# A change to a kernel

A Trainium2 kernel in Tile. Each change is traced through the code before it is run; then its result is given, and at the end why.

## The inputs

From the reference program:

~~~python
D_MODEL = 1024
BATCH = 1
SEQ = 512
DEPTH = 1
CTX_LEN = 256
GRID_W = 64
D_FOURIER = D_MODEL // 2
FOURIER_GROUPS = 4
FOURIER_GROUP_DIM = D_FOURIER // FOURIER_GROUPS
D_REC = D_MODEL - D_FOURIER
REC_HEADS = 4
REC_HEAD_DIM = D_REC // REC_HEADS
CHUNK = 64
SUB_CHUNK = 16
N_EXPERTS = 16
EC_CAPACITY_FACTOR = 2
D_EXPERT = 2816
NORM_EPS = 1e-6
D_IN = D_FOURIER + 5 * D_REC
N_ADA = 6
kernel_name = "hybrid_fnet_hgrn2_ec_moe_dit"
_drawn_inputs = setup_inputs
def setup_inputs(seed: int = 0) -> dict:
    key = jax.random.key(seed)
    ks = jax.random.split(key, 20)
    nrm = lambda k, shape, s: jax.random.normal(k, shape, jnp.float32) * s
    D = D_MODEL
    return {
        "x": nrm(ks[0], (BATCH, SEQ, D), 1.0),
        "c": nrm(ks[1], (BATCH, D), 1.0),
        "ctx": nrm(ks[2], (BATCH, CTX_LEN, D), 1.0),
        "c_ctx": nrm(ks[3], (D,), 1.0),
        "w_ada": nrm(ks[4], (DEPTH, D, N_ADA * D), 0.5 * D ** -0.5),
        "b_ada": nrm(ks[5], (DEPTH, N_ADA * D), 0.01),
        "g_mix": 1.0 + nrm(ks[6], (DEPTH, D), 0.02),
        "w_in": nrm(ks[7], (DEPTH, D, D_IN), D ** -0.5),
        "w_fourier": nrm(ks[8], (DEPTH, FOURIER_GROUPS, FOURIER_GROUP_DIM, FOURIER_GROUP_DIM), FOURIER_GROUP_DIM ** -0.5),
        "lb_logits": nrm(ks[9], (DEPTH + 1, 2, D_REC), 0.5),
        "g_rec": 1.0 + nrm(ks[10], (DEPTH, D_REC), 0.02),
        "w_out": nrm(ks[11], (DEPTH, D, D), D ** -0.5),
        "g_ffn": 1.0 + nrm(ks[12], (DEPTH, D), 0.02),
        "w_router": nrm(ks[13], (DEPTH, D, N_EXPERTS), D ** -0.5),
        "w_exp_gate": nrm(ks[14], (DEPTH, N_EXPERTS, D, D_EXPERT), D ** -0.5),
        "w_exp_up": nrm(ks[15], (DEPTH, N_EXPERTS, D, D_EXPERT), D ** -0.5),
        "w_exp_down": nrm(ks[16], (DEPTH, N_EXPERTS, D_EXPERT, D), D_EXPERT ** -0.5),
        "g_final": 1.0 + nrm(ks[17], (D,), 0.02),
    }
def setup_inputs(seed=0):
    import zlib
    import numpy as np
    out = dict(_drawn_inputs(seed))
    spreads = {}
    factors = {'ctx': 8.0,
     'c_ctx': 8.0,
     'b_ada': 5.599,
     'g_mix': 8.0,
     'lb_logits': 8.0,
     'g_rec': 8.0,
     'g_ffn': 8.0,
     'g_final': 2.871}
    for name, (base, spread) in spreads.items():
        noise = np.random.default_rng([zlib.crc32(name.encode()), seed]).standard_normal(out[name].shape)
        drawn = base * np.exp(spread * noise) if base else spread * noise
        out[name] = __import__('jax').numpy.asarray(drawn.astype(out[name].dtype))
    for name, factor in factors.items():
        out[name] = (out[name] * factor).astype(out[name].dtype)
    return out
~~~

## The kernel

This version passes the check below. Parts that the changes do not touch are left out, as marked.

~~~python
from contextlib import ExitStack
import numpy as np
import concourse.bass as bass
from concourse import mybir
from concourse._compat import with_exitstack
from concourse.masks import make_identity
F32 = mybir.dt.float32
F32R = mybir.dt.float32r
BF16 = mybir.dt.bfloat16
I32 = mybir.dt.int32
AF = mybir.ActivationFunctionType
ALU = mybir.AluOpType
AX = mybir.AxisListType
PSUM = bass.MemoryType.PSUM
P = 128
S = 512
CT = 256
D = 1024
NK = D // P
NH = 4
NE = 16
CAP = 64
DE = 2816
HALF = DE // 2
EPS = 1e-6
NROW = HALF // P
NSLOT_L = 7
NSLOT_R = 6
ADA_AT = (1, 4)
ADA_END = 5
TURN_AT = (6, 7)
CTX_NORM = (2, 0)
CTX_TURN = ((2, 4), (3, 0), (3, 1), (3, 3))
CTX_MOD = ((3, 0), (3, 1), (3, 3), (3, 4))
WARM = (44, 0, 4, 0, 0, 6, 12)
TURN = 3.0
TURN1 = 1.3
INIT_AT = 4
CTXF = 3
C_COND = 0
C_BADA = 16
C_GMIX = 64
C_GFFN = 72
C_GREC = 80
C_LB = 84
C_GFIN = 100
C_VEC = 108
C_WR = 0
C_WF = 128
C_MAT = 640
K_CC = 0
K_SC = 128
K_MASK = 256
K_IOTA = 448
K_TRI = 512
K_ALL = 640
NPOS = S // 2 + 1
NEV = S // 4 + 1
def raw(ap, offset, dims):
    return bass.AP(ap.tensor, ap.offset + offset, [list(ap.ap[0])] + [list(d) for d in dims])
@with_exitstack
def hybrid_kernel(ctx: ExitStack, tc, x, ctxt, small, const, pos, w_ada, b_ada, w_in, w_out,
                  wg, wu, wd, out):
    nc = tc.nc
    nv, ns, ng, nt = nc.vector, nc.scalar, nc.gpsimd, nc.tensor
    ALL = slice(None)
    EN = mybir.EngineType
    front = ExitStack()
    ps = ctx.enter_context(tc.tile_pool(name="ps", bufs=1, space=PSUM))
    NB = {"acc": 4, "c": 2, "m": 1, "z": 1}
    def bank(tag, name):
        return ps.tile([P, 512], F32, tag=tag, bufs=NB[tag], name=name)
    pz = ctx.enter_context(tc.tile_pool(name="pz", bufs=1, side="left"))
    pk = tc.alloc_tile_pool(name="pk", bufs=1, side="left")
    p1b = tc.alloc_tile_pool(name="p1b", bufs=1, side="left")
    wst = tc.alloc_tile_pool(name="wst", bufs=1, side="right")
    hl = tc.alloc_tile_pool(name="hl", bufs=1, side="right")
    pc = tc.alloc_tile_pool(name="pc", bufs=1, side="left")
    sm = hl.tile([P, C_VEC], F32, name="sm")
    ns.dma_start(sm, small[:, :C_VEC])
    smm = hl.tile([P, C_MAT], F32, name="smm")
    cst = hl.tile([P, K_ALL], F32, name="cst")
    ident = pz.tile([P, P], F32, name="ident")
    make_identity(nc, ident)
    ones = pz.tile([P, 32], F32, name="ones")
    ng.memset(ones, 1.0)
    mhalf = pz.tile([P, 8], F32, name="mhalf")
    ng.memset(mhalf, -0.5)
    gt2b = pz.tile([P, 512], F32, name="gt2b")
    mask = cst[:, K_MASK:K_MASK + 192].rearrange("p (l t) -> p l t", l=6).bitcast(I32)
    one = ones[:, 0:1]
    def rms_scale(r_out, ss, n, width):
        nv.tensor_scalar(r_out, ss, 1.0 / width, EPS, op0=ALU.mult, op1=ALU.add)
        ng.tensor_tensor(r_out, r_out, mhalf[:, :n], op=ALU.pow)
    xlat = pk.tile([P, 4, D], F32, tag="rows", name="xlat")
    xctx = p1b.tile([P, 2, D], F32, tag="u", name="xctx")
    RB, SB = 4, 4
    def raw_tile(name):
        return wst.tile([P, 2, 512], F32, tag="raw", bufs=RB, name=name)
    def load_seg(col, kk, name):
        w = raw_tile(name)
        nc.sync.dma_start(w, w_in[kk * 256:(kk + 1) * 256, col:col + 512]
                          .rearrange("(a p) f -> p a f", p=P))
        return w
    def split_tile(w, name, low=None):
        wh = wst.tile([P, 2, 512], F32R, tag="wh", bufs=SB, name=f"{name}h")
        wl = wst.tile([P, 2, 512], F32R, tag="wl", bufs=SB, name=f"{name}l")
        ns.copy(wh, w)
        (low or nv).tensor_tensor(wl, w, wh.bitcast(F32), op=ALU.subtract)
        return wh, wl
    def mm3(o, a, b, start, stop):
        nt.matmul(o, lhsT=a[0], rhs=b[0], start=start, stop=False)
        nt.matmul(o, lhsT=a[1], rhs=b[0], start=False, stop=False)
        nt.matmul(o, lhsT=a[0], rhs=b[1], start=False, stop=stop)
    def pick(pair, sl):
        return (pair[0][sl], pair[1][sl])
# ... lines 117 to 119 left out
    lb = pz.tile([P, 2, NH], F32, name="lb")
    omlb = pz.tile([P, 2, NH], F32, name="omlb")
    lbt = pz.tile([P, 2, 8], F32, name="lbt")
    lbm = pz.tile([P, 8], F32, name="lbm")
    cs = hl.tile([P, NK, 32], F32, name="cs")
    ng.memset(cs, 0.0)
    cond = sm[:, C_COND:C_COND + 16].rearrange("p (k r) -> p k r", r=2)
    csig = pz.tile([P, NK, 2], F32, name="csig")
    bada = sm[:, C_BADA:C_BADA + 48]
    def ada_mm(acc, k, j, w, n):
        nt.matmul(acc[32 * j:32 * j + 32, :n], lhsT=cs[:, k, :], rhs=w,
                  start=(k == 0), stop=(k == NK - 1), tile_position=(0, 32 * j))
    a1 = pz.tile([P, 2, NK], F32, name="a1")
    sh1 = pz.tile([P, 2, NK], F32, name="sh1")
    class AdaFirst:
        def __init__(self, n):
            self.n = n
            if n % 2 == 0:
                w = p1b.tile([P, 2, 4, 256], F32, tag="v", name=f"adaw{n}_v")
                self.w = [w[:, 0], w[:, 1]] + [pc.tile([P, 4, 256], F32, tag=f"fctx{d}", name=f"adaw{n}_{d}")
                                               for d in range(2)]
            else:
                self.w = [wst.tile([P, 4, 256], F32, tag="wh" if t % 2 else "wl", bufs=SB, name=f"adaw{n}_{t}")
                          for t in range(4)]
            for t in range(4):
                h, a = divmod(t, 2)
                c0 = a * D + n * 256
                for half in range(2):
                    k0 = 4 * half + 2 * h
                    nc.sync.dma_start(self.w[2 * a + half][:, 2 * h:2 * h + 2],
                                      w_ada[k0 * P:(k0 + 2) * P, c0:c0 + 256].rearrange("(b p) d -> p b d", p=P))
        def part(self, t):
            if t == 0:
                self.acc = bank("m" if self.n == 0 else "z", f"adaA{self.n}")
            for b in range(2):
                for j in range(4):
                    k = 2 * t + b + 4 * (j % 2)
                    nt.matmul(self.acc[32 * j:32 * j + 32, :256], lhsT=cs[:, k, :],
                              rhs=self.w[j][:, 2 * t + b, :],
                              start=(t == 0 and b == 0), stop=(t == 1 and b == 1), tile_position=(0, 32 * j))
        def finish(self):
            n = self.n
            hs = slice(2 * n, 2 * n + 2)
            row = pc.tile([P, 256], F32, tag="gcc", bufs=2, name=f"adar{n}")
            nv.tensor_copy(row, self.acc[:, :256])
            tp = bank("m", f"adaT{n}")
            for i in range(2):
                nt.matmul(tp[:, 4 * i:4 * i + 4], lhsT=row[:, i * P:(i + 1) * P],
                          rhs=sel.rearrange("p a r -> p (a r)"), start=True, stop=True)
            src = raw(tp[:], 0, [[1, 2], [2, 2], [4, 2]])
            t = pc.tile([P, 2, 2], F32, tag="adat", bufs=2, name=f"adat{n}")
            nv.tensor_tensor(t, src[:, :, 1], bada[:, 8 + 2 * n:10 + 2 * n][:, None].to_broadcast([P, 2, 2]),
                             op=ALU.add)
            nv.scalar_tensor_tensor(a1[:, :, hs], t, 1.0,
                                    sm[:, C_GMIX:C_GMIX + 8][:, None, hs].to_broadcast([P, 2, 2]),
                                    op0=ALU.add, op1=ALU.mult)
            nv.tensor_tensor(sh1[:, :, hs], src[:, :, 0], bada[:, hs][:, None].to_broadcast([P, 2, 2]),
                             op=ALU.add)
    fq = p1b.tile([P, NH, 3, S], F32, tag="fq", name="xT_")
    xT = fq.rearrange("p h a s -> p (h a s)").rearrange("p (k n) -> p k n", n=S + CT)
    ssq = pz.tile([P, 6], F32, name="ssq")
    rr = pz.tile([P, 6], F32, name="rr")
    def norm_rows(i, rows):
        junk = p1b.tile([P, D], F32, tag="gg", name=f"junk{i}")
        ns.activation(junk, rows, AF.Square, accum_out=ssq[:, i:i + 1])
        rms_scale(rr[:, i:i + 1], ssq[:, i:i + 1], 1, D)
        nv.tensor_scalar(rows, rows, rr[:, i:i + 1], None, op0=ALU.mult)
    def turn_lat(tp, k, i):
        nt.transpose(tp[:, i * P:(i + 1) * P], xlat[:, i, k * P:(k + 1) * P], ident)
    def evict_lat(tp, k):
        (ns.copy if k % 2 else nv.tensor_copy)(xT[:, k, :S], tp)
    def turn_ctx(k):
        tp = bank("c", f"xTc{k}")
        for a in range(2):
            for i in range(2):
                nt.transpose(tp[:, (2 * a + i) * P:(2 * a + i + 1) * P],
                             xctx[:, i, (k + a) * P:(k + a + 1) * P], ident)
        (ns.copy if k % 4 else nv.tensor_copy)(xT[:, k:k + 2, S:], tp.rearrange("p (a n) -> p a n", a=2))
    hlA = hl.tile([P, 2, 4, S], F32R, name="hlA")
    hl2 = tc.alloc_tile_pool(name="hl2", bufs=1, side="right")
    hlB = hl2.tile([P, 2, 4, S], F32R, name="hlB")
    def lat(k, sl=ALL):
        t = hlB if k < 4 else hlA
        return (t[:, 0, k % 4, sl], t[:, 1, k % 4, sl])
    hctx = (pc.tile([P, NK, CT], F32R, name="hctx_h"), pc.tile([P, NK, CT], F32R, name="hctx_l"))
    CTX_LOW = lambda k: ng if k % 2 else nv
    mods = pc.tile([P, 4, S], F32, tag="adaacc", name="mods")
    def modulate(k, r, between=None):
        src = xT[:, k, :S] if r == 0 else xT[:, k, S:]
        hi, lo = lat(k) if r == 0 else pick(hctx, (ALL, k))
        ns.activation(hi, src, AF.Identity, bias=sh1[:, r, k:k + 1], scale=a1[:, r, k:k + 1])
        m = mods[:, k % 4, :S if r == 0 else CT]
        nv.tensor_scalar(m, src, a1[:, r, k:k + 1], sh1[:, r, k:k + 1], op0=ALU.mult, op1=ALU.add)
        if between:
            between()
        (nv if r == 0 else CTX_LOW(k)).tensor_tensor(lo, m, hi.bitcast(F32), op=ALU.subtract)
    class Segment:
        def __init__(self, name, col, rows, with_ctx, low=None):
            self.name, self.col, self.rows, self.with_ctx = name, col, rows, with_ctx
            self.al, self.low = None, low
            self.loaded = {}
            self.parts = {}
            self.ahead, self.follow = False, None
        def split(self, kk, a, high=None, low=None):
            if kk not in self.loaded:
                self.load(kk)
            if a == 0:
                self.parts[kk] = [wst.tile([P, 2, 512], F32R, tag=t, bufs=SB, name=f"{self.name}{kk}{t}")
                                  for t in ("wh", "wl")]
            w, (wh, wl) = self.loaded[kk], self.parts[kk]
            (high or ns.copy)(wh[:, a], w[:, a])
            if low:
                low.tensor_tensor(wl[:, a], w[:, a], wh[:, a].bitcast(F32), op=ALU.subtract)
                return
            ng.tensor_tensor(wl[:, a], w[:, a], wh[:, a].bitcast(F32), op=ALU.subtract)
        def load(self, kk):
            self.loaded[kk] = load_seg(self.col, kk, f"{self.name}{kk}r")
        def units(self, kk):
            if self.al is None:
                self.al = [bank("acc", f"{self.name}_l{i}") for i in range(4)]
                self.ac = [bank("c", f"{self.name}_c{i}") for i in range(2)] if self.with_ctx else []
            if kk in self.parts:
                w2 = self.parts.pop(kk)
            else:
                if kk not in self.loaded:
                    self.load(kk)
                w2 = split_tile(self.loaded.pop(kk), f"{self.name}{kk}", self.low)
            for a in range(2):
                k = 2 * kk + a
                if self.ahead and kk + 1 < 4:
                    self.split(kk + 1, a)
                elif self.ahead and self.follow:
                    self.follow.split(0, a)
                st, sp = k == 0, k == NK - 1
                w = pick(w2, (ALL, a))
                for i in range(4):
                    cb = slice(i * P, (i + 1) * P)
                    if self.rows:
                        mm3(self.al[i], lat(k, cb), w, st, sp)
                    else:
                        mm3(self.al[i], pick(w, (ALL, cb)), lat(k), st, sp)
                    yield
                if self.with_ctx and self.rows:
                    for i in range(2):
                        mm3(self.ac[i], pick(hctx, (ALL, k, slice(i * P, (i + 1) * P))), w, st, sp)
                        yield
                elif self.with_ctx:
                    for i in range(4):
                        cb = slice(i * P, (i + 1) * P)
                        mm3(self.ac[i // 2][:, (i % 2) * CT:(i % 2 + 1) * CT],
                            pick(w, (ALL, cb)), pick(hctx, (ALL, k)),
                            st and i % 2 == 0, sp and i % 2 == 1)
                        if i % 2:
                            yield
        def step(self, kk):
            for _ in self.units(kk):
                pass
    class AdaGroup:
        def __init__(self, g):
            self.g, self.acc = g, None
        def step(self, k):
            g = self.g
            if self.acc is None:
                self.acc = pc.tile([P, 2, D], F32, tag="adaacc", name=f"adaacc{g}")
            w = (adabuf[0][:, 0:2], adabuf[0][:, 2:4], adabuf[1])[k % 3]
            nc.sync.dma_start(w, w_ada[k * P:(k + 1) * P, g * 2048:(g + 1) * 2048]
                              .rearrange("p (a d) -> p a d", a=2))
            for a in range(2):
                if k == 0:
                    nv.tensor_scalar(self.acc[:, a], w[:, a], cs[:, k, :1], None, op0=ALU.mult)
                else:
                    nv.scalar_tensor_tensor(self.acc[:, a], w[:, a], cs[:, k, :1], self.acc[:, a],
                                            op0=ALU.mult, op1=ALU.add)
        def finish(self):
            g = self.g
            brow = pc.tile([P, 512], F32, tag="gcc", bufs=2, name=f"brow{g}")
            ng.memset(brow, 0.0)
            for j in range(4):
                c0 = g * 2048 + j * 512
                ng.dma_start(brow[32 * j:32 * j + 1, :], b_ada[:, c0:c0 + 512])
            row = pc.tile([P, 512], F32, tag="gcc", bufs=2, name=f"adag{g}")
            acc = bank("z", f"ada{g}")
            for j in range(4):
                nt.matmul(acc[32 * j:32 * j + 32], lhsT=ones, rhs=self.acc[:, j // 2, (j % 2) * 512:(j % 2 + 1) * 512],
                          start=True, stop=True, tile_position=(0, 32 * j))
            nv.tensor_tensor(row, acc, brow, op=ALU.add)
            tp = bank("m", f"adagT{g}")
            for i in range(4):
                nt.transpose(tp[:, i * P:(i + 1) * P], row[:, i * P:(i + 1) * P], ident)
            return row, raw(tp[:], 0, [[32, 4], [P, 4]])
    sq = Segment("q", 512, False, False)
    sff = Segment("ff", 1536, False, True, ng)
    sfb = Segment("fb", 2048, False, True, ng)
    sv = Segment("v", 1024, True, True, ng)
    sg = Segment("g", 2560, False, False, ng)
    su = Segment("u", 0, False, False, ng)
    sel = pz.tile([P, 2, 2], F32, name="sel")
    idv = ident.rearrange("p (a b r) -> p a b r", a=2, b=2)
# ... lines 318 to 321 left out
    def active(n):
        for _ in range(n):
            nt.transpose(idle[:, :P], ident, ident)
# ... lines 325 to 329 left out
    for kk in range(2):
        sq.load(kk)
    tps = [bank("acc", f"xTp{k}") for k in range(4)]
    for i in range(4):
        norm_rows(i, xlat[:, i, :])
# ... lines 335 to 373 left out
        for m, _ in enumerate(sq.units(n)):
# ... lines 375 to 395 left out
    fq = p1b.tile([P, NH, 3, S], F32, tag="fq", name="fq")
# ... lines 397 to 399 left out
    v_all = p1b.tile([P, 4, 512], F32, tag="v", name="v")
    v_lat = [v_all[:, i] for i in range(4)]
    s0 = p1b.tile([P, 2, NH, P], F32, name="s0")
    v_ctx = [pc.tile([P, 512], F32, name=f"vc{i}") for i in range(2)]
    fctx = [pc.tile([P, NH, CT], F32, tag=f"fctx{d}", name=f"fctx{d}") for d in range(2)]
    def gates_ctx(d, seg):
        for b in range(2):
            hs = slice(2 * b, 2 * b + 2)
            ns.activation(fctx[d][:, hs, :], seg.ac[b].rearrange("p (h n) -> p h n", h=2), AF.Sigmoid)
            for i in (2 * b, 2 * b + 1):
                nv.tensor_scalar(fctx[d][:, i, :], fctx[d][:, i, :], omlb[:, d, i:i + 1],
                                 lb[:, d, i:i + 1], op0=ALU.mult, op1=ALU.add)
    def gates_lat(d, seg, i):
        ns.activation(fq[:, i, d, :], seg.al[i], AF.Sigmoid)
        nv.tensor_scalar(fq[:, i, d, :], fq[:, i, d, :], omlb[:, d, i:i + 1], lb[:, d, i:i + 1],
                         op0=ALU.mult, op1=ALU.add)
    zero = pc.tile([P, CT], F32, name="zero")
    ng.memset(zero, 0.0)
    def ctx_states(d):
        gs = []
        for b in range(2):
            g = pc.tile([P, 2, CT], F32, tag="gcc", bufs=2, name=f"gcc{d}_{b}")
            ng.memset(g[:, :, CT - 1:CT] if d == 0 else g[:, :, 0:1], 1.0)
            for a in range(2):
                f = fctx[d][:, 2 * b + a, :]
                o, i_ = (g[:, a, CT - 2::-1], f[:, CT - 1:0:-1]) if d == 0 else (g[:, a, 1:], f[:, :CT - 1])
                nv.tensor_tensor_scan(o, i_, zero[:, :CT - 1], 1.0, ALU.mult, ALU.add)
            nv.scalar_tensor_tensor(g, fctx[d][:, 2 * b:2 * b + 2, :], -1.0, g, op0=ALU.add, op1=ALU.mult)
            gs.append(g)
        yield
        for b in range(2):
            tp = bank("m", f"kcT{d}_{b}")
            for a in range(2):
                for n in range(2):
                    nt.transpose(tp[:, (2 * a + n) * P:(2 * a + n + 1) * P], gs[b][:, a, n * P:(n + 1) * P], ident)
            kt = pc.tile([P, 4, P], F32, tag="kct", name=f"kct{d}_{b}")
            ns.copy(kt.rearrange("p a b -> p (a b)"), tp)
            yield
            so = bank("z", f"s0p{d}_{b}")
            for a in range(2):
                h = 2 * b + a
                for n in range(2):
                    nt.matmul(so[:, a * P:(a + 1) * P], lhsT=kt[:, 2 * a + n, :],
                              rhs=v_ctx[n][:, h * P:(h + 1) * P], start=(n == 0), stop=(n == 1))
            ns.activation(s0[:, d, 2 * b:2 * b + 2, :], so[:, :2 * P].rearrange("p (a e) -> p a e", a=2),
                          AF.Copy, scale=-1.0)
            yield
    adabuf = (pk.tile([P, 4, D], F32, tag="rows", name="adabuf0"),
              p1b.tile([P, 2, D], F32, tag="gg", name="adabuf1"))
    ag1, ag2 = AdaGroup(1), AdaGroup(2)
    for kk in range(4):
        sv.step(kk)
        ag1.step(2 * kk)
        ag1.step(2 * kk + 1)
    for i in range(4):
        ns.copy(v_lat[i], sv.al[i])
    for i in range(2):
        ns.copy(v_ctx[i], sv.ac[i])
    gt1b = hl.tile([P, D], F32, name="gt1b")
    arow1, atp = ag1.finish()
    sh2 = pz.tile([P, NK], F32, name="sh2")
    nv.tensor_copy(sh2.rearrange("p (j i) -> p j i", j=2), atp[:, 2:4, :])
    for j in range(2):
        src = arow1[32 * j:32 * j + 1, :]
        ns.dma_start(gt1b[:, j * 512:(j + 1) * 512],
                     bass.AP(src.tensor, src.offset, [list(src.ap[0]), [0, P], [1, 512]]))
    for kk in range(4):
        sff.step(kk)
        ag2.step(2 * kk)
        ag2.step(2 * kk + 1)
    gates_ctx(0, sff)
    for i in range(NH):
        gates_lat(0, sff, i)
    arow2, atp = ag2.finish()
    a2 = pz.tile([P, NK], F32, name="a2")
    nv.scalar_tensor_tensor(a2.rearrange("p (j i) -> p j i", j=2), atp[:, 0:2, :], 1.0,
                            sm[:, C_GFFN:C_GFFN + 8].rearrange("p (j i) -> p j i", j=2),
                            op0=ALU.add, op1=ALU.mult)
    for j in range(2):
        src = arow2[64 + 32 * j:65 + 32 * j, :]
        ns.dma_start(gt2b[64 * j:64 * j + 64, :],
                     bass.AP(src.tensor, src.offset, [list(src.ap[0]), [0, 64], [1, 512]]))
    cst0 = ctx_states(0)
    next(cst0)
    for kk in range(4):
        for n, _ in enumerate(sfb.units(kk)):
            if kk > 0 and n % 8 == 4:
                next(cst0, None)
    for _ in cst0:
        pass
    for i in range(2):
        gates_lat(1, sfb, i)
    gates_ctx(1, sfb)
    for i in range(2, NH):
        gates_lat(1, sfb, i)
    class Filler:
        def __init__(self):
            self.q = []
            self.due = []
            self.new = []
        def add(self, name, gen):
            self.q.append((name, gen))
        def post(self, fn):
            self.new.append(fn)
        def flush(self):
            for fn in self.due:
                fn()
            self.due, self.new = self.new, []
        def take(self, n):
            c = 0.0
            while n > 0 and self.q:
                try:
                    c = next(self.q[0][1]) or 0.65
                    self.flush()
                    n -= 1
                except StopIteration:
                    self.q.pop(0)
            if not self.q:
                self.flush()
                self.flush()
            return c
        def until(self, name):
            while any(nm == name for nm, _ in self.q):
                self.take(1)
    sg.ahead = su.ahead = True
    sg.follow = su
    for a in range(2):
        sg.split(0, a)
    gg = p1b.tile([P, NH, S], F32, tag="gg", name="gg")
    front.enter_context(tc.manual_schedule(engines={EN.PE, EN.DVE, EN.Activation, EN.Pool}))
    fill = Filler()
    early = pz.tile([P, 1], F32, name="early")
    ns.activation(early, fq[:, NH - 1, 1, :1], AF.Silu)
    def gate_out(i):
        ns.activation(gg[:, i, :], sg.al[i], AF.Silu)
    def g_units():
        for kk in range(4):
            for n, _ in enumerate(sg.units(kk)):
                if kk == 3 and n >= 4:
                    fill.post(lambda i=n - 4: gate_out(i))
                yield
    fill.add("g", g_units())
    for _ in ctx_states(1):
        fill.take(CTXF)
    pc.release()
    ph = tc.alloc_tile_pool(name="ph", bufs=1, side="left", reuse_waits="tile")
    mr = pk.tile([P, 2, NH, S], F32R, tag="rows", name="mr")
    mrh = [mr[:, 0, h, :] for h in range(NH)]
    mrl = [mr[:, 1, h, :] for h in range(NH)]
    HEADS = {}
    INIT = {}
    def head_init(h):
        f, q = fq[:, h, 0:2, :], fq[:, h, 2, :]
        X = ph.tile([P, 4, S], F32, tag="X", bufs=2, name=f"X{h}")
        kms = {}
        def merge(B, g):
            if g == 0:
                kms[B] = ph.tile([P, S], F32, tag="km", bufs=2, name=f"km{h}_{B}")
            ns.copy(kms[B].rearrange("p (n g b) -> p n g b", g=2, b=B)[:, :, g, :],
                    X[:, 3 * g, :].rearrange("p (n g b) -> p n g b", g=2, b=B)[:, :, g, :])
        ks = ph.tile([P, S], F32, tag="ks", bufs=1, name=f"ks{h}")
        Ts = [f]
        n = S // 2
        while n >= 4:
            Ts.append(ph.tile([P, 2, n], F32, tag=f"T{S // n}", bufs=1 if n >= S // 8 else 2, name=f"T{h}_{S // n}"))
            n //= 2
        def decay(i):
            v = Ts[i].rearrange("p s (n g) -> p s n g", g=2)
            (ng if i < 3 else nv).tensor_tensor(Ts[i + 1], v[:, :, :, 0], v[:, :, :, 1], op=ALU.mult)
# ... lines 569 to 582 left out
    def head_scores(h):
        X, ks, kms, merge, Ts, decay = INIT.pop(h)
        f, q = fq[:, h, 0:2, :], fq[:, h, 2, :]
        at = ph.tile([P, 4, P], F32, tag="at", bufs=2, name=f"at{h}")
        dg = ph.tile([P, 4, 32], F32, tag="dg", bufs=2, name=f"dg{h}")
        def quads(l, kf, qf):
            b = bank("c", f"sc{h}_{l}")
            for c in range(4):
                for qd in range(4):
                    t0 = c * P + qd * 32
                    nt.matmul(b[32 * qd:32 * qd + 32, 32 * c:32 * c + 32],
                              lhsT=kf(t0), rhs=qf(t0), start=True, stop=True,
                              tile_position=(0, 32 * qd))
            return b[:, :P].rearrange("p (c t) -> p c t", c=4)
        def take_scores(l, sc):
            if l == 1:
                ns.copy(dg, sc)
            else:
                nv.copy_predicated(dg, mask[:, l][:, None, :].to_broadcast([P, 4, 32]), sc)
        B = 1
        l = 1
        while B < P:
# ... lines 605 to 622 left out
            XA = X[:, 0:2, :].rearrange("p s (n g b) -> p s n g b", g=2, b=B)[:, :, :, 0, :]
            XB = X[:, 2:4, :].rearrange("p s (n g b) -> p s n g b", g=2, b=B)[:, :, :, 1, :]
# ... lines 625 to 650 left out
    def head_out(h):
        X, T, at = HEADS.pop(h)
        hc = slice(h * P, (h + 1) * P)
        st = ph.tile([P, 2, 3, P], F32, tag="st", name=f"st{h}")
        order = ((0, 1, 2), (3, 2, 1))
        kts = []
        def turn_keys(d):
            tp = bank("mz"[d], f"ktp{h}_{d}")
            for i, c in enumerate(order[d]):
                nt.transpose(tp[:, i * P:(i + 1) * P], X[:, 3 * d, c * P:(c + 1) * P], ident)
            kt = ph.tile([P, 3, P], F32, tag="kt", bufs=2, name=f"kt{h}_{d}")
            kts.append(kt)
            fill.post(lambda: ns.copy(kt.rearrange("p a b -> p (a b)"), tp[:, :384]))
        def states(d):
            dp = bank("mz"[d], f"dS{h}_{d}")
            for i, c in enumerate(order[d]):
                nt.matmul(dp[:, i * P:(i + 1) * P], lhsT=kts[d][:, i, :], rhs=v_lat[c][:, hc],
                          start=True, stop=True)
            def update():
                for i, c in enumerate(order[d]):
                    prev = s0[:, d, h, :] if i == 0 else st[:, d, i - 1, :]
                    nv.scalar_tensor_tensor(st[:, d, i, :], prev, T[:, d, c:c + 1],
                                            dp[:, i * P:(i + 1) * P], op0=ALU.mult, op1=ALU.add)
            fill.post(update)
        for d in range(2):
            turn_keys(d)
# ... lines 677 to 681 left out
        for c in range(4):
# ... lines 683 to 685 left out
            sb = s0[:, 1, h, :] if c == 3 else st[:, 1, 2 - c, :]
            nt.matmul(oc, lhsT=at[:, c, :], rhs=v_lat[c][:, hc], start=True, stop=False)
            nt.matmul(oc, lhsT=X[:, 2, tk], rhs=sf, start=False, stop=False)
            nt.matmul(oc, lhsT=X[:, 1, tk], rhs=sb, start=False, stop=True)
            if c == 1:
                yield
        y = ph.tile([P, 4, P], F32, tag="y", name=f"y{h}")
        ss = ph.tile([P, 4], F32, tag="oss", name=f"oss{h}")
        rh = ph.tile([P, 4], F32, tag="orr", name=f"orr{h}")
        tmp = ph.tile([P, S], F32, tag="ytmp", name=f"ytmp{h}")
        def squares():
            for c in range(4):
                ns.activation(y[:, c, :], op[:, c * P:(c + 1) * P], AF.Square, accum_out=ss[:, c:c + 1])
        def scaled():
            for c in range(4):
                ns.activation(y[:, c, :], op[:, c * P:(c + 1) * P], AF.Copy, scale=rh[:, c:c + 1])
        def gated():
            nv.scalar_tensor_tensor(tmp, op, sm[:, C_GREC + h:C_GREC + h + 1], gg[:, h, :],
                                    op0=ALU.mult, op1=ALU.mult)
        fill.post(squares)
        yield
        rms_scale(rh, ss, 4, P)
        fill.post(scaled)
        yield
        for c in range(4):
            nt.transpose(op[:, c * P:(c + 1) * P], y[:, c, :], ident)
        fill.post(gated)
        yield
        fill.post(lambda: ns.copy(mrh[h], tmp))
        yield
        (nv if h == NH - 1 else ng).tensor_tensor(mrl[h], tmp, mrh[h].bitcast(F32), op=ALU.subtract)
        yield
    raws, wos = {}, {}
    def load_out(k):
        raws[k] = raw_tile(f"wo{k}r")
        nc.sync.dma_start(raws[k].rearrange("p a f -> p (a f)"), w_out[k * P:(k + 1) * P, :])
    def gate_cols(k, a, eng):
        eng.tensor_tensor(raws[k][:, a], raws[k][:, a], gt1b[:, a * 512:(a + 1) * 512], op=ALU.mult)
    def split_high(k, a):
        if a == 0:
            wos[k] = [wst.tile([P, 2, 512], F32R, tag=t, bufs=SB, name=f"wo{k}{t}") for t in ("wh", "wl")]
        ns.copy(wos[k][0][:, a], raws[k][:, a])
    def split_low(k, a, eng):
        wh, wl = wos[k]
        eng.tensor_tensor(wl[:, a], raws[k][:, a], wh[:, a].bitcast(F32), op=ALU.subtract)
# ... lines 731 to 733 left out
    def out_mm(i, k, hf):
        mm3(oacc[i][hf], pick(mix[k], (ALL, slice(i * P, (i + 1) * P))), pick(wos[k], (ALL, hf)),
            k == 0, k == NK - 1)
    FT = {}
    H = S // 2
    def after_u():
        u_sb = p1b.tile([P, NH, S], F32, tag="u", name="u_sb")
        def wo_step(k, n):
            if n in (0, 2):
                gate_cols(k, n // 2, nv if k < 3 else ng)
            elif n in (3, 5):
                split_high(k, n // 4)
            elif n in (4, 6):
                split_low(k, n // 6, ng)
        for kk in range(4):
            for n, _ in enumerate(su.units(kk)):
                if kk == 3 and n >= 4:
                    fill.post(lambda i=n - 4: ns.copy(u_sb[:, i, :], su.al[i]))
                if kk == 2 and n == 0:
                    hl2.release()
                    FT["pt"] = pt = tc.alloc_tile_pool(name="pt", bufs=1, side="right", reuse_waits="tile")
                    ptab = pt.tile([P, 2, 2, NPOS], F32, name="ptab")
# ... lines 756 to 761 left out
        ab = pt.tile([P, 2, 512], F32, name="ab")
        folds, fts, rs, o = {}, {}, {}, {}
        def prep(a):
            pb = bank("acc", f"abp{a}")
            nt.matmul(pb, lhsT=cst[:, K_CC + a * P:K_CC + (a + 1) * P], rhs=smm[:, C_WF:C_WF + 512],
                      start=True, stop=True)
            fill.post(lambda: ns.copy(ab[:, a, :], pb))
        def fold(g, eng):
            u = u_sb[:, g, :]
            fe = pt.tile([P, H], F32, tag="fe", bufs=2, name=f"fe{g}")
            be = pt.tile([P, 2], F32, tag="be", bufs=4, name=f"be{g}")
            ng.memset(fe[:, 0:1], 0.0)
            eng.tensor_tensor(fe[:, 1:], u[:, 1:H], u[:, S - 1:H:-1], op=ALU.add)
            eng.tensor_tensor(u[:, S - 1:H:-1], u[:, 1:H], u[:, S - 1:H:-1], op=ALU.subtract)
            eng.tensor_tensor(be[:, 0:1], u[:, 0:1], u[:, H:H + 1], op=ALU.add)
            eng.tensor_tensor(be[:, 1:2], u[:, 0:1], u[:, H:H + 1], op=ALU.subtract)
            folds[g] = fe, be
        def turned(g):
            fe, u = folds[g][0], u_sb[:, g, :]
            tp = bank("acc", f"fdT{g}")
            for a, src in enumerate((fe[:, :P], fe[:, P:], u[:, H:H + P], u[:, H + P:])):
                nt.transpose(tp[:, a * P:(a + 1) * P], src, ident)
            fts[g] = pt.tile([P, 4, P], F32, tag="fdt", bufs=2, name=f"fdt{g}")
            fill.post(lambda: ns.copy(fts[g].rearrange("p a b -> p (a b)"), tp))
        def positions(g):
            ft, be = fts[g], folds[g][1]
            rs[g] = r = pt.tile([P, 2, NPOS], F32, tag="pq", bufs=2, name=f"pq{g}")
# ... lines 789 to 795 left out
            def evict():
                ns.activation(r[:, 0, :NEV], pps[0][:, :NEV], AF.Identity, bias=be[:, 0:1])
                ns.activation(r[:, 0, NEV:], pps[0][:, NEV:NPOS], AF.Identity, bias=be[:, 1:2])
                ns.copy(r[:, 1, :], pps[1][:, :NPOS])
            fill.post(evict)
        def channels(g):
            o[g] = []
            for a in (1, 0):
                pp = bank("acc", f"fo{g}_{a}")
                nt.matmul(pp[:, :NPOS], lhsT=ab[:, a, g * P:(g + 1) * P], rhs=rs[g][:, a, :],
                          start=True, stop=True)
                o[g].append(pp)
            fill.post(lambda: ns.copy(rs[g][:, 1, :], o[g][0][:, :NPOS]))
            fill.post(lambda: out_rows(g))
        def out_rows(g):
            oc, bs = o[g][1], rs[g][:, 1, :]
            tmp = fts[g].rearrange("p a b -> p (a b)")
            nv.tensor_tensor(tmp[:, 0:H + 1:2], oc[:, :NEV], bs[:, :NEV], op=ALU.subtract)
            nv.tensor_tensor(tmp[:, 1:H:2], oc[:, NEV:NPOS], bs[:, NEV:NPOS], op=ALU.subtract)
            nv.tensor_tensor(tmp[:, S - 2:H:-2], oc[:, 1:NEV - 1], bs[:, 1:NEV - 1], op=ALU.add)
            nv.tensor_tensor(tmp[:, S - 1:H:-2], oc[:, NEV:NPOS], bs[:, NEV:NPOS], op=ALU.add)
        def out_split(g, low):
            tmp = fts[g].rearrange("p a b -> p (a b)")
            if low:
                ng.tensor_tensor(mf[:, 1, g, :], tmp, mf[:, 0, g, :].bitcast(F32), op=ALU.subtract)
            else:
                ns.copy(mf[:, 0, g, :], tmp)
        def out(i, k):
            for hf in range(2):
                out_mm(i, k, hf)
                yield 0.65
# ... lines 827 to 832 left out
        for g in (0, 2):
# ... lines 834 to 840 left out
            if g == 0:
                fill.post(lambda: fold(2, nv))
                fill.post(lambda: wo_step(3, 3))
                fill.post(lambda: wo_step(3, 5))
            yield -1.7
            positions(g + 1)
            if g == 0:
                fill.post(lambda: fold(3, ng))
                fill.post(lambda: wo_step(3, 4))
            yield -1.7
            channels(g)
            if g == 0:
                fill.post(lambda: wo_step(3, 6))
            yield -0.85
            channels(g + 1)
            fill.post(lambda g=g: out_split(g, False))
            yield 0.85
            yield 0
            fill.post(lambda g=g: out_split(g, True))
            fill.post(lambda g=g: out_split(g + 1, False))
            yield 0
            fill.post(lambda g=g: out_split(g + 1, True))
            yield -0.1
        for i in range(2):
            oacc[i] = [bank("acc", f"op{i}_{hf}") for hf in range(2)]
        for k in range(4):
            for i in range(2):
                yield from out(i, k)
    fill.add("u", after_u())
    def all_scores():
        for h in range(NH):
            scores = head_scores(h)
            while True:
                for _ in range(2):
                    fill.flush()
                if next(scores, 0) == 0:
                    break
                yield
            OUTS.append(Steps(head_out(h), (0.65, 1.3, 1.3, 1.3, 0, 0.43)))
    class Steps:
        def __init__(self, gen, costs=()):
            self.gen, self.costs, self.n = gen, costs, 0
        def cost(self):
            return self.costs[self.n] if self.n < len(self.costs) else 0
        def step(self):
            self.n += 1
            return next(self.gen, self) is not self
    OUTS, INITS = [], []
    def step_all():
        for lst in (OUTS, INITS):
            for g in list(lst):
                if not g.step():
                    lst.remove(g)
    PE = [0.0]
    def fill_to(t, n=99):
        while PE[0] < t and fill.q and n:
            n -= 1
            c = fill.take(1)
            PE[0] += abs(c)
            if c < 0:
                break
    for _ in head_init(0):
        fill.take(1)
    for n, _ in enumerate(all_scores()):
        PE[0] += 1.1 if n % 7 == 2 else 0.55
        if n % 7 == INIT_AT and n < 21:
            INITS.append(Steps(head_init(n // 7 + 1)))
        for g in OUTS:
# ... lines 909 to 914 left out
        for _ in range(2):
# ... lines 916 to 934 left out
    px = tc.alloc_tile_pool(name="px", bufs=1, side="left", reuse_waits="tile")
    acc_x = px.tile([P, 4, D], F32, name="acc_x")
    wl_pool = tc.alloc_tile_pool(name="wl", bufs=1, side="left", reuse_waits="tile")
# ... lines 938 to 948 left out
    pq = tc.alloc_tile_pool(name="pq", bufs=1, side="right")
    w2 = pq.tile([P, NK, NE], F32, name="w2")
    nv.tensor_tensor(w2, wr, a2[:, :, None].to_broadcast([P, NK, NE]), op=ALU.mult)
    aff = pz.tile([P, 4, NE], F32, name="aff")
    posm = pz.tile([P, 4, NE], F32, name="posm")
    rr2 = pz.tile([P, 4], F32, name="rr2")
    ss2 = pz.tile([P, 4], F32, name="ss2")
    mx = pz.tile([P, 4], F32, name="mx")
    sme = pz.tile([P, 4], F32, name="sme")
    b16 = pz.tile([P, NE], F32, name="b16")
    tri = pq.tile([P, 2, P], BF16, name="tri")
    nv.tensor_copy(tri[:, 0, :], cst[:, K_TRI:K_TRI + P])
    ng.memset(tri[:, 1, :], 1.0)
    iota = pz.tile([P, CAP], F32, name="iota")
    nv.tensor_copy(iota, cst[:, K_IOTA:K_IOTA + CAP])
    gcol = pz.tile([P, NK], F32, name="gcol")
    nv.tensor_copy(gcol, sm[:, C_GFIN:C_GFIN + NK])
    sh2r = pq.tile([P, NK, P], F32, tag="x2t", bufs=2, name="sh2r")
    ng.tensor_copy(sh2r, sh2[:, :, None].to_broadcast([P, NK, P]))
    cand = [pq.tile([NE, (CAP if i else 0) + P], F32, name=f"cand{i}") for i in range(4)]
    junk2 = pq.tile([P, D], F32, name="junk2")
    ssh = pq.tile([P, 4, 2], F32, name="ssh")
    x2ts = {}
    def finish(i, hf):
        for k in range(4, NK, 2):
            for kk in (k, k + 1):
                out_mm(i, kk, hf)
            if k + 2 < NK:
                yield
        hs = slice(hf * 512, (hf + 1) * 512)
        nv.tensor_tensor(acc_x[:, i, hs], oacc[i][hf], acc_x[:, i, hs], op=ALU.add)
        ns.activation(junk2[:, hs], acc_x[:, i, hs], AF.Square, accum_out=ssh[:, i, hf:hf + 1])
        yield
    def turn_rows(i, hf):
        if hf == 0:
            x2ts[i] = pq.tile([P, NK, P], F32, tag="x2t", bufs=2, name=f"x2t{i}")
        tp = bank("acc" if i < 3 else "c", f"x2tp{i}_{hf}")
        for a in range(4):
            k = 4 * hf + a
            nt.transpose(tp[:, a * P:(a + 1) * P], acc_x[:, i, k * P:(k + 1) * P], ident)
        (nv.tensor_copy if hf and i == 3 else ns.copy)(x2ts[i][:, 4 * hf:4 * hf + 4].rearrange("p a n -> p (a n)"), tp)
    def scale(i):
        r = rr2[:, i:i + 1]
        nv.tensor_scalar(r, ssh[:, i, 0:1], ssh[:, i, 1:2], 1.0 / D, op0=ALU.add, op1=ALU.mult)
        nv.tensor_scalar(r, r, EPS, None, op0=ALU.add)
        ng.tensor_tensor(r, r, mhalf[:, :1], op=ALU.pow)
    def logits(i):
        lp = bank("acc", f"lp{i}")
        for k in range(NK):
            nt.matmul(lp[:, :NE], lhsT=x2ts[i][:, k, :], rhs=w2[:, k, :], start=(k == 0), stop=(k == NK - 1))
        af = aff[:, i, :]
        nv.scalar_tensor_tensor(af, lp[:, :NE], rr2[:, i:i + 1], b16, op0=ALU.mult, op1=ALU.add)
        nv.tensor_reduce(mx[:, i:i + 1], af, axis=AX.X, op=ALU.max, negate=True)
        ns.activation(af, af, AF.Exp, bias=mx[:, i:i + 1], accum_out=sme[:, i:i + 1])
        nv.reciprocal(sme[:, i:i + 1], sme[:, i:i + 1])
        nv.tensor_scalar(af, af, sme[:, i:i + 1], None, op0=ALU.mult)
    def aff_rows(i):
        tp = bank("acc", f"affT{i}")
        nt.transpose(tp[:NE, :P], aff[:, i, :], ident)
        nv.tensor_copy(cand[i][:, CAP if i else 0:], tp[:NE, :P])
    m8 = pq.tile([NE, CAP // 8, 8], F32, name="m8")
    def top(n):
        for r in range(CAP // 8):
            o = cand[n + 1][:, 8 * r:8 * r + 8] if n < 3 else m8[:, r]
            nv.max(o, cand[n])
            if n < 3 or r < CAP // 8 - 1:
                nv.match_replace(cand[n], o, cand[n], -1.0)
    def router_shift():
        bp = bank("acc", "b16p")
        for k in range(NK):
            nt.matmul(bp[:, :NE], lhsT=sh2r[:, k, :], rhs=wr[:, k, :], start=(k == 0), stop=(k == NK - 1))
        ns.copy(b16, bp[:, :NE])
# ... lines 1021 to 1041 left out
    xn = pk.tile([P, 4, D], F32, tag="rows", name="xn")
# ... lines 1043 to 1050 left out
    ge = pq.tile([P, 4, NE], F32, name="ge")
    tied = pq.tile([P, 4, 2, NE], BF16, name="tied")
# ... lines 1053 to 1061 left out
    need = pq.tile([P, NE], F32, name="need")
    tie = pq.tile([P, 4, NE], F32, name="tie")
# ... lines 1064 to 1074 left out
    wr_pool = tc.alloc_tile_pool(name="wr", bufs=1, side="right", reuse_waits="tile")
    nslot = NSLOT_L + NSLOT_R
    cnt = [0]
    def slot(name):
        i = cnt[0] % nslot
        cnt[0] += 1
        return (wl_pool if i < NSLOT_L else wr_pool).tile([P, DE], F32, tag=f"w{i}", name=name)
    ahead = {}
    def load_slot(src, name):
        if name in ahead:
            return ahead.pop(name)
        t = slot(name)
        nc.sync.dma_start(t, src)
        return t
# ... lines 1089 to 1091 left out
    pe = tc.alloc_tile_pool(name="pe", bufs=1, side="right", reuse_waits="tile")
    CH = ((0, 512), (512, 512), (1024, 384))
    def gather(xst, oh, e, k):
        if e == 0:
            gather.gp, o = bank("c", f"gp{e}_{k}"), 0
        else:
            if k % 4 == 0:
                gather.gp = bank("m", f"gp{e}_{k}")
            o = (k % 4) * P
        for i in range(4):
            nt.matmul(gather.gp[:, o:o + P], lhsT=xn[:, i, k * P:(k + 1) * P],
                      rhs=oh[:, i].rearrange("p a j -> p (a j)"), start=(i == 0), stop=(i == 3))
        ns.activation(xst[:, k].rearrange("p a j -> p (a j)"), gather.gp[:, o:o + P], AF.Identity,
                      bias=sh2[:, k:k + 1], scale=a2[:, k:k + 1])
    xst = None
    for e in range(NE):
        fresh = e % 2 == 0
        if fresh:
            oh = pe.tile([P, 4, 2, CAP], F32, tag="oh", name=f"oh{e}")
# ... lines 1111 to 1113 left out
            xst = pe.tile([P, NK, 2, CAP], F32, tag="xst", name=f"xst{e}")
            if e > 0:
                for k in range(NK):
                    gather(xst, oh, e, k)
        def up(w, name, first=False):
            b = [bank("acc", f"{name}{e}_{i}") for i in range(3)]
            if first:
# ... lines 1121 to 1131 left out
        hid = pe.tile([P, HALF], F32, tag="hid", name=f"hid{e}")
# ... lines 1133 to 1137 left out
        ohg = pe.tile([P, 4, 2, CAP], F32, tag="ohg", name=f"ohg{e}")
# ... lines 1139 to 1145 left out
        oht = pe.tile([P, S], F32, tag="oht", name=f"oht{e}")
# ... lines 1147 to 1150 left out
        hidT = pe.tile([P, NROW, P], F32, tag="hidT", name=f"hidT{e}")
# ... lines 1152 to 1177 left out
        ye = pe.tile([P, 512], F32, tag="ye", name=f"ye{e}")
# ... lines 1179 to 1187 left out
    gt2f = pe.tile([P, D], F32, tag="xst", name="gt2f")
# ... lines 1189 to 1192 left out
    gfin = pe.tile([P, HALF], F32, tag="hid", name="gfin")
# ... lines 1194 to 1198 left out
    ssf = pe.tile([P, 4, 5], F32, name="ssf")
    rf = pe.tile([P, 4], F32, name="rf")
    junkf = pe.tile([P, S], F32, tag="ohg", name="junkf")
    wdq = wd[NE - 1].rearrange("(h p r) d -> p h r d", h=2, p=P)
    BLOCKS = ((0, 256), (256, 256), (512, 256), (768, 128), (896, 128))
# ... lines 1204 to 1219 left out
    def combine_last(n, db):
# ... lines 1221 to 1223 left out
        ye = pe.tile([P, 256], F32, tag="ye", name=f"yq{n}")
# ... lines 1225 to 1258 left out
        for _ in part:
# ... lines 1260 to 1292 left out
def kernel(**inputs):
# ... lines 1294 to 1319 left out
    for name, v in ins.items():
        v = np.ascontiguousarray(v)
        arrays[f"in_{name}_dram"] = v
        args.append(nc.dram_tensor(f"in_{name}_dram", v.shape, mybir.dt.from_np(v.dtype),
                                   kind="ExternalInput").ap())
    args.append(nc.dram_tensor("out_0_dram", (S, D), F32, kind="ExternalOutput").ap())
# ... lines 1326 to 1330 left out
~~~

## The check

Each version is built for the chip and then run in the instruction-level simulator with its race detector on. The run must end, and the outputs must be finite and agree with the reference within bounds. A version can fail by a data race, a semaphore race, a deadlock, NaN or inf, wrong values, a read of memory that it has not written, or a refusal by the build. The simulator fills memory that was never written with NaN and refuses most reads of bytes that still belong to an earlier tile. Tile gives a tile its slot at its first write; tiles of one tag take their slots in the order in which the code first writes them, while other ready work may be reordered; a deadlock over slots is found when the kernel is built.

## Change 1, to the kernel above

~~~diff
--- before.py
+++ after.py
@@ -214,8 +214,9 @@
             between()
         (nv if r == 0 else CTX_LOW(k)).tensor_tensor(lo, m, hi.bitcast(F32), op=ALU.subtract)
     class Segment:
-        def __init__(self, name, col, rows, with_ctx, low=None):
+        def __init__(self, name, col, rows, with_ctx, low=None, with_lat=True):
             self.name, self.col, self.rows, self.with_ctx = name, col, rows, with_ctx
+            self.with_lat = with_lat
             self.al, self.low = None, low
             self.loaded = {}
             self.parts = {}
@@ -236,7 +237,7 @@
             self.loaded[kk] = load_seg(self.col, kk, f"{self.name}{kk}r")
         def units(self, kk):
             if self.al is None:
-                self.al = [bank("acc", f"{self.name}_l{i}") for i in range(4)]
+                self.al = [bank("acc", f"{self.name}_l{i}") for i in range(4)] if self.with_lat else []
                 self.ac = [bank("c", f"{self.name}_c{i}") for i in range(2)] if self.with_ctx else []
             if kk in self.parts:
                 w2 = self.parts.pop(kk)
@@ -252,7 +253,7 @@
                     self.follow.split(0, a)
                 st, sp = k == 0, k == NK - 1
                 w = pick(w2, (ALL, a))
-                for i in range(4):
+                for i in range(4 if self.with_lat else 0):
                     cb = slice(i * P, (i + 1) * P)
                     if self.rows:
                         mm3(self.al[i], lat(k, cb), w, st, sp)
@@ -310,7 +311,8 @@
     sq = Segment("q", 512, False, False)
     sff = Segment("ff", 1536, False, True, ng)
     sfb = Segment("fb", 2048, False, True, ng)
-    sv = Segment("v", 1024, True, True, ng)
+    svc = Segment("vc", 1024, True, True, ng, with_lat=False)
+    sv = Segment("v", 1024, True, False, ng)
     sg = Segment("g", 2560, False, False, ng)
     su = Segment("u", 0, False, False, ng)
     sel = pz.tile([P, 2, 2], F32, name="sel")
@@ -448,13 +450,14 @@
               p1b.tile([P, 2, D], F32, tag="gg", name="adabuf1"))
     ag1, ag2 = AdaGroup(1), AdaGroup(2)
     for kk in range(4):
-        sv.step(kk)
-        ag1.step(2 * kk)
-        ag1.step(2 * kk + 1)
-    for i in range(4):
-        ns.copy(v_lat[i], sv.al[i])
+        svc.step(kk)
+        ag1.step(kk)
     for i in range(2):
-        ns.copy(v_ctx[i], sv.ac[i])
+        ns.copy(v_ctx[i], svc.ac[i])
+    for kk in range(2):
+        sff.step(kk)
+        ag1.step(4 + 2 * kk)
+        ag1.step(5 + 2 * kk)
     gt1b = hl.tile([P, D], F32, name="gt1b")
     arow1, atp = ag1.finish()
     sh2 = pz.tile([P, NK], F32, name="sh2")
@@ -463,13 +466,23 @@
         src = arow1[32 * j:32 * j + 1, :]
         ns.dma_start(gt1b[:, j * 512:(j + 1) * 512],
                      bass.AP(src.tensor, src.offset, [list(src.ap[0]), [0, P], [1, 512]]))
-    for kk in range(4):
+    for kk in range(2, 4):
         sff.step(kk)
-        ag2.step(2 * kk)
-        ag2.step(2 * kk + 1)
+        ag2.step(kk - 2)
     gates_ctx(0, sff)
     for i in range(NH):
         gates_lat(0, sff, i)
+    cst0 = ctx_states(0)
+    next(cst0)
+    for kk in range(4):
+        for n, _ in enumerate(sfb.units(kk)):
+            if kk > 0 and n % 8 == 4:
+                next(cst0, None)
+        if kk < 3:
+            ag2.step(2 + 2 * kk)
+            ag2.step(3 + 2 * kk)
+    for _ in cst0:
+        pass
     arow2, atp = ag2.finish()
     a2 = pz.tile([P, NK], F32, name="a2")
     nv.scalar_tensor_tensor(a2.rearrange("p (j i) -> p j i", j=2), atp[:, 0:2, :], 1.0,
@@ -479,14 +492,6 @@
         src = arow2[64 + 32 * j:65 + 32 * j, :]
         ns.dma_start(gt2b[64 * j:64 * j + 64, :],
                      bass.AP(src.tensor, src.offset, [list(src.ap[0]), [0, 64], [1, 512]]))
-    cst0 = ctx_states(0)
-    next(cst0)
-    for kk in range(4):
-        for n, _ in enumerate(sfb.units(kk)):
-            if kk > 0 and n % 8 == 4:
-                next(cst0, None)
-    for _ in cst0:
-        pass
     for i in range(2):
         gates_lat(1, sfb, i)
     gates_ctx(1, sfb)
@@ -521,10 +526,10 @@
         def until(self, name):
             while any(nm == name for nm, _ in self.q):
                 self.take(1)
-    sg.ahead = su.ahead = True
-    sg.follow = su
+    sv.ahead = sg.ahead = su.ahead = True
+    sv.follow, sg.follow = sg, su
     for a in range(2):
-        sg.split(0, a)
+        sv.split(0, a)
     gg = p1b.tile([P, NH, S], F32, tag="gg", name="gg")
     front.enter_context(tc.manual_schedule(engines={EN.PE, EN.DVE, EN.Activation, EN.Pool}))
     fill = Filler()
@@ -538,6 +543,13 @@
                 if kk == 3 and n >= 4:
                     fill.post(lambda i=n - 4: gate_out(i))
                 yield
+    def v_units():
+        for kk in range(4):
+            for n, _ in enumerate(sv.units(kk)):
+                if kk == 3 and n >= 4:
+                    fill.post(lambda i=n - 4: ns.copy(v_lat[i], sv.al[i]))
+                yield
+    fill.add("v", v_units())
     fill.add("g", g_units())
     for _ in ctx_states(1):
         fill.take(CTXF)
@@ -709,6 +721,7 @@
         yield
         for c in range(4):
             nt.transpose(op[:, c * P:(c + 1) * P], y[:, c, :], ident)
+        fill.until("g")
         fill.post(gated)
         yield
         fill.post(lambda: ns.copy(mrh[h], tmp))
@@ -876,6 +889,7 @@
                 if next(scores, 0) == 0:
                     break
                 yield
+            fill.until("v")
             OUTS.append(Steps(head_out(h), (0.65, 1.3, 1.3, 1.3, 0, 0.43)))
     class Steps:
         def __init__(self, gen, costs=()):
~~~

### Trace

**Step 1. The diff, hunk by hunk.**
1. `Segment.__init__` gains `with_lat=True`.
2. `units`: `self.al` is `[]` without the latent half; otherwise four "acc" banks.
3. The latent loop runs `range(4 if self.with_lat else 0)`.
4. `svc` (column 1024, context only) is new; `sv` becomes latent only.
5. The v phase becomes `svc` with `ag1.step(0..3)`, the `v_ctx` copies, then `sff` kk 0 and 1 with `ag1.step(4..7)`.
6. `sff` kk 2 and 3 take `ag2.step(0)` and `(1)`; `ctx_states(0)` and `sfb` move up, with `ag2.step(2..7)`; `ag2.finish` follows them.
7. The old `cst0` block goes.
8. `sv` joins the `ahead`/`follow` chain: v, g, u.
9. `v_units` is queued in `fill` before "g"; it posts the `v_lat` copies.
10. `head_out` calls `fill.until("g")` before posting `gated`.
11. `all_scores` calls `fill.until("v")` before creating `head_out`.

**Step 2. Segment without latents.** For `svc`, `self.al = []`. Would each `units` call allocate again? The test is `if self.al is None`, and `[]` is not None, so `ac` is made once. At kk=0, a=0, k=0, `st` is true and `mm3(self.ac[i], pick(hctx, ...), w, st, sp)` starts each of two "c" banks; at k=7 the last matmul stops them. The two sums lie in separate banks, so neither start clears the other's bits. Nothing printed reads `svc.al`.

**Step 3. Ada step counts.** `ag1`: kk 0..3 gives k=0,1,2,3; the sff trips give 4,5 and 6,7. `ag2`: `kk - 2` gives 0,1; then kk=0 gives 2,3, kk=1 gives 4,5, kk=2 gives 6,7, and kk=3 is skipped. Each runs eight times in order, and `k == 0` initialises the accumulator. The "adaacc" tag has one slot: `ag2.acc` is first written after `ag1.finish`, whose ones-matmuls read `ag1.acc`. That releases the slot without a cycle.

**Step 4. The "gcc" tag, two slots.** After the four `adar` tiles of the opening, first-write order is now brow1, row1, gcc0_0, gcc0_1, brow2, row2, gcc1_0, gcc1_1. Could `brow2` wait on something issued after it? It needs gcc0_0 back, whose last readers are the b=0 transposes in `ctx_states(0)`; `for _ in cst0: pass` precedes `ag2.finish`. `row2` needs gcc0_1, read in the b=1 part of the same generator. `gcc1_0` and `gcc1_1` need brow2 and row2, whose add, transposes and DMA to `gt2b` all come earlier. No wait points forward.

**Step 5. "m", "z" and "c" banks.** `ag1.finish` uses z then m, and its `atp` is read into `sh2` at once. `ctx_states(0)` takes m and z in turn; `ag2.finish` takes them only after exhaustion. On "c": `svc.ac` is read by `ns.copy(v_ctx[i], svc.ac[i])` before `sff` begins; `sff.ac` is read by `gates_ctx(0, sff)` before `sfb` begins. `v_ctx` is written before the `s0p` matmuls. During `sfb`, `units` gives 12 yields per kk, so `n % 8 == 4` hits once in each of kk 1, 2 and 3; the remainder is drained.

**Step 6. Who still needs `pc` after its release?** `hctx` and `mods` live there. The late `sv` has `with_ctx` false, so it reads `lat(k, cb)` only, from `hlA` and `hlB`. `ctx_states(1)` yields five times, so `fill.take(3)` runs 15 units of v before `pc.release()`; v units 16 to 32 follow without any `pc` tile. `hl2.release()` sits in `su` at kk=2, n=0, after all of v and g in the queue, and `hlB` serves k<4 only. Every latent read of `hlB` is therefore issued.

**Step 7. "acc" banks from v to g.** At v kk=3, n=4 posts c0 and that flush only queues it. The next flush runs c0, n=6 runs c1, n=7 runs c2 and leaves c3 due. The next `take` meets StopIteration, pops "v", and runs g's first unit, which writes `sg.al[0]`, the slot c0 freed. The flush then issues c3, before `sg.al[3]` is first written at n=3. Under the manual order PE waits for ACT copies already issued, so no cycle forms. The g to u handover has the same arithmetic with `gate_out`.

**Step 8. Is `v_lat` written before its reads?** Context states read only `v_ctx`. Latent readers are in `head_out`: `rhs=v_lat[c][:, hc]`. Before its creation stands `fill.until("v")`. Popping "v" inside `take(1)` leaves n at 1, so the loop runs a g unit and its flush issues c3. Thus all four copies precede the first `head_out` step. If "v" was popped earlier, that same step had already flushed c3. The `v_all` slot's earlier owners, the `adaw` tiles, end in the opening.

**Step 9. Is `gg` written before `gated`?** Now g may still be unfinished at head 0. `fill.until("g")` pops "g" only by going on to one u unit, whose flush runs the last due `gate_out(3)`; `gated` is posted afterwards. Would the extra flushes disturb `scaled` or `squares`? They preserve order and only issue posts sooner, behind work already issued. `scaled` was posted before a yield, and the transposes' requirement that it be flushed is unaltered by later flushes. Re-entry would need `head_out` to run inside a fill generator; `step_all` is the printed caller, outside `take`. Some stepping lines are left out.

**Step 10. Weights.** `sv.split(0, a)` creates parts for a=0 and a=1. At each kk, `split(kk + 1, a)` prepares the next; at kk=3 `follow.split(0, a)` makes g0, and later u0. While v and g run, at most two wh/wl pairs are live against four slots. Each split ACT copy and Pool subtraction is issued before the matmuls that need it. `wl` is F32R and read back through `hi.bitcast(F32)` unchanged; no new operand touches PSUM from Pool. The v copies are ACT reads of PSUM into SBUF, which the Trainium skill's PSUM page allows, and they touch banks PE has finished with by the tracked dependency.

**Step 11. `gt2b` and `a2`.** `arow2` is read by ACT DMAs before `pc.release`; its consumers come in the router and expert parts. `gg` follows `adabuf1` on tag "gg", last read by `ag2.step(5)`; `mr` follows `adabuf0`, last used by `ag2.step(7)`. All lie before the manual section.

**Step 12. Tail.** The queue holds 32 more units, so more of "u" may remain at the end of `all_scores`. The draining lines before `px` are left out, as are parts of `after_u` and `head_scores`, and decide nothing on the page.

**Step 13. Weighing.** No printed line gives a fault. The riskiest new access is the `v_lat` read in `head_out`, closed by `fill.until("v")` with the extra flush of step 7; next is `gg`, closed by `fill.until("g")`. The residual risk is the unseen drain after the longer queue, or an unseen prefetch of `sv`. The forecast is that the version passes.

Verdict before the run: it passes the check (chance of passing: 77 in 100).

### Result

The version passed the check.

## Why change 1 passed

A near version read memory that it had not written, or went out of bounds:

~~~text
RuntimeError: Attempt to read data for sbuf tensor gg_1339 (id: 134) accessed memory that's potentially conflicting with
  - adabuf1_651 (line 450, id: 81)
~~~

From that version to this one:

~~~diff
--- before.py
+++ after.py
@@ -722,4 +722,5 @@
         for c in range(4):
             nt.transpose(op[:, c * P:(c + 1) * P], y[:, c, :], ident)
+        fill.until("g")
         fill.post(gated)
         yield
~~~

The likeliest break was `gated`, which reads `gg[:, h, :]` in `nv.scalar_tensor_tensor(tmp, op, ..., gg[:, h, :], ...)`. `gg` is written only by `gate_out(i)`, which `g_units` posts at its last four units. The change puts 32 `sv` units before "g" in `fill`, so g finishes later against the heads.

`fill.until("g")` stands just before `fill.post(gated)`. It draws units until "g" is popped. That same `take(1)` goes on to one u unit, whose flush issues `gate_out(3)`. Every write of `gg` is thus issued before `gated`, and Tile orders the read after it.

The near version lacks just this line. Its message says `gg_1339` was read where `adabuf1_651` conflicts: both are `p1b` tiles of tag "gg", and a slot passes on at the first write. So `gated` was issued before a `gate_out`, likely for an early head; the message names no instruction. Before the change g stood first in `fill` and its units were drawn earlier, so no such line stood there. The rule comes from the check's statement and the message. `fill.until("v")` guards `v_lat` likewise; its removal is not run.

On a chip. No chip run of this version is shown, and a pass in the simulator leaves that open.

The trace in hindsight. The forecast was right. Step 9 decided it: it asks whether `gg` is written before `gated` and closes that with `fill.until("g")` and the u unit's flush, which the near version's message bears out. Step 11 correctly names the earlier owner of the slot, `adabuf1`, last used at `ag2.step(5)`. Step 13 ranked `v_lat` first and `gg` second; the near run only shows the second. One sentence of step 10 is false, without bearing on the result: the split's subtraction reads back `wh`, through `wh[:, a].bitcast(F32)`, and writes `wl`; `hi.bitcast(F32)` stands in `modulate`. Steps 9 and 12 left the omitted stepping and draining lines open, and the simulator pass settles those doubts for the check.

To carry over. When work is inserted ahead of a producer in a hand-ordered filler queue, check each consumer's issue point for a line that forces the producer's last posted write out first, the flush delay included.
